# A change to a kernel

A Trainium2 kernel in raw Bass. Each change is traced through the code before it is run; then its result is given, and at the end why.

## The inputs

From the reference program:

~~~python
D_MODEL = 1024
BATCH = 1
SEQ = 512
DEPTH = 1
GRID_W = 64
CTX_LEN = 256
N_MIX_GROUPS = 4
D_GROUP = D_MODEL // N_MIX_GROUPS
D_MIX = N_MIX_GROUPS * D_GROUP
A_HEADS = 4
A_QK = 32
A_V = D_GROUP // A_HEADS
Q_BLOCK = 128
ROPE_BASE = 10000.0
B_HEADS = 4
B_DIM = D_GROUP // B_HEADS
WIN_R = 8
WIN_C = 16
POOL_SIZES = (2, 4, 8, 16)
POOL_CH = D_GROUP // len(POOL_SIZES)
HY_CH = D_GROUP
HY_ORDER = 2
HY_SHORT = 3
HY_BANDS = 16
HY_EMB = 1 + 2 * HY_BANDS
HY_HIDDEN = 64
HY_SIN_FREQ = 1.0
HY_MIN_DECAY = math.log(1e-2) / 1.5
HY_MAX_DECAY = math.log(1e-2) / 0.3
D_IN = 2 * A_HEADS * 2 * A_QK + A_HEADS * A_V + 3 * B_HEADS * B_DIM + D_GROUP + (HY_ORDER + 1) * HY_CH
N_EXPERTS = 16
N_EXPERT_GROUPS = 4
TOPK_GROUPS = 1
TOP_K = 2
D_EXPERT = 512
EPS = 1e-6
F32 = jnp.float32
DEPTH_2 = 2
N_META = 16
BLOCK = 128
META_PAD = BLOCK - N_META
RMS_EPS = 1e-6
NEG_INF = -1e30
LRU_WIDTH = D_MODEL // 2
LRU_HEADS = 8
LRU_BLOCK_W = LRU_WIDTH // LRU_HEADS
CONV_W = 4
LRU_C = 8.0
def setup_inputs(seed=0):
    out = dict(first_inputs(seed))
    for name, value in second_inputs(seed + 1).items():
        if name != "x":
            out[name + "_2"] = value
    return out
def setup_inputs(seed=0):
    import zlib
    import numpy as np
    out = dict(_drawn_inputs(seed))
    spreads = {}
    factors = {'a_lambda': 8.0,
     'b_rpb': 8.0,
     'mix_norm_ab_2': 3.708,
     'lru_b_a_2': 44.077,
     'lru_b_i_2': 32.54,
     'q_norm_2': 8.0,
     'k_norm_2': 8.0,
     'attn_sinks_2': 200.0,
     'mix_norm_ret_2': 75.863,
     'lru_conv_b_2': 4.927,
     'ffn_norm_2': 8.0}
    for name, (base, spread) in spreads.items():
        noise = np.random.default_rng([zlib.crc32(name.encode()), seed]).standard_normal(out[name].shape)
        drawn = base * np.exp(spread * noise) if base else spread * noise
        out[name] = jnp.asarray(drawn.astype(out[name].dtype))
    for name, factor in factors.items():
        out[name] = (out[name] * factor).astype(out[name].dtype)
    return out
~~~

## The kernel

This version passes the check below. Parts that the changes do not touch are left out, as marked.

~~~python
import math
from contextlib import ExitStack
import concourse.bass as bass
from concourse import mybir
ALU = mybir.AluOpType
ACT = mybir.ActivationFunctionType
AX_X = mybir.AxisListType.X
F32 = mybir.dt.float32
U32 = mybir.dt.uint32
I32 = mybir.dt.int32
P = 128
D = 1024
KT = D // P
S = 512
C = 256
META = 16
T2 = META + S
HALF2 = T2 // 2
NKEY = C + S
ST = S // P
NKT = NKEY // P
# ... lines 22 to 25 left out
EXPERTS = 16
# ... lines 27 to 39 left out
RING = 12
TILE = 1024
# ... lines 42 to 49 stand in the diff
    ("ret", 12 * RET_HEADS), ("ret_out", 16),
    ("ffn1", 2 * FFT + 24),
# ... lines 52 to 57 left out
START, N_TILES = {}, 0
for _name, _n in STREAM:
    START[_name] = N_TILES
# ... lines 61 to 73 left out
    at, out = 0, {}
# ... lines 75 to 79 left out
    def __init__(self, banks, order, after, released, order_step=0, free_step=0):
        self.bank, self.banks, self.order, self.after, self.released = banks[0], banks, order, after, released
        self.order_step, self.free_step = order_step, free_step
class Banks:
    def __init__(self):
        self.order = 0
# ... lines 86 to 88 left out
    def take(self, *banks):
        after = sorted({self.last[b] for b in banks if self.last[b] is not None})
        first = banks[0]
        self.releases[first] += 1
        p = Product(banks, self.order, after, self.releases[first])
        for b in banks:
            self.last[b] = (first, self.releases[first])
        self.order += 1
        return p
    def many(self, n, banks=tuple(range(8))):
        out = []
        for _ in range(n):
            out.append(self.take(banks[self.turn % len(banks)]))
            self.turn += 1
        return out
# ... lines 104 to 108 left out
        for bank in set(pattern):
# ... lines 110 to 140 left out
def plan():
# ... lines 142 to 144 left out
    r["f_h1"], r["f_h2"] = b.many(2, first_seven)
    r["f_h3"] = b.many(8, first_seven)
    r["x_sum"], r["ms_x"], r["f_sum"], r["f_norm"] = b.many(4, first_seven)
    r["f_spec"] = b.many(4, first_seven)
    r["mod1_rows"] = b.take(7)
# ... lines 150 to 172 stand in the diff
    def turned(s, kind):
        r["T", s, kind] = [b.take(5), b.take(6)]
    def weighed(s, kind):
        if s >= 0:
            r["PV", s, kind] = b.take(6)
    scores(0, "A")
    scores(0, "B")
    for s in range(len(STEPS)):
# ... lines 181 to 183 left out
        scores(s + 1, "B")
        turned(s, "B")
        if s % 2 == 1:
            r["out_1", s // 2] = b.take(7)
        weighed(s, "A")
# ... lines 189 to 206 stand in the diff
    r["before_jobs"] = b.settle()
    r["moe_out"] = b.many(8)
    r["ab_sum"], r["ms_ab"] = b.many(2)
# ... lines 210 to 262 left out
GROUPS = [(t, a) for t in range(5) for a in range(2)]
HALVES2 = [(0, HALF2), (HALF2, HALF2)]
QK_ORDER = [4, 0, 1, 2, 3]
# ... lines 266 to 283 left out
for _name, _n in (("ms_x", 1), ("ms_c", 1), ("ms_2", 1), ("ms_meta", 1), ("ms_ab", 1), ("ms_f", 1), ("qk_ms", 5),
                  (("ffn_ms", 0), 2), ("ms_ret", 2), (("ffn_ms", 1), 1)):
    _made += _n
# ... lines 287 to 298 stand in the diff
    c_off, c_n = offsets(CONST)
    f_off, f_n = offsets(FILTER)
    with ExitStack() as ctx:
        def sb(name, *shape):
            return ctx.enter_context(nc.sbuf_tensor(name, [P, *shape], F32))
        def sem(name):
            return ctx.enter_context(nc.semaphore(name))
        weights_and_work = sb("weights_and_work", RING * TILE + 23552)
        ring = weights_and_work[:, 0:RING * TILE].rearrange("p (r t) -> p r t", r=RING)
        arena = weights_and_work[:, RING * TILE:RING * TILE + 23552]
        x = sb("residual", KT, T2)
        h_flat = sb("normed", KT * NKEY)
# ... lines 311 to 315 left out
        ps = ctx.enter_context(nc.psum_tensor("products", [P, 8, 512], F32))
        h1 = h_flat[:, :].rearrange("p (k t) -> p k t", k=KT)
        h2 = h_flat[:, 0:KT * T2].rearrange("p (k t) -> p k t", k=KT)
        def par(name):
            o, n = s_off[name]
            return small[:, o:o + n]
# ... lines 322 to 324 left out
        def piece(of, at, *shape):
            n = math.prod(shape)
            v = of[:, at:at + n]
            if len(shape) == 2:
                v = v.rearrange("p (a b) -> p a b", a=shape[0])
            if len(shape) == 3:
                v = v.rearrange("p (a b c) -> p a b c", a=shape[0], b=shape[1])
            if len(shape) == 4:
                v = v.rearrange("p (a b c e) -> p a b c e", a=shape[0], b=shape[1], c=shape[2])
            return v
        con_flat = const[:, :]
        ident, ones, head_ones = con("ident"), con("ones"), con("head_ones")
# ... lines 337 to 339 left out
        silu_c = piece(tiny, 2, KT, 2)
        mod1 = piece(tiny, 18, 16, 2)
        gain1 = piece(tiny, 50, KT, 2)
        mod2 = tiny[:, 66:98]
# ... lines 344 to 365 left out
        ks = piece(arena, 2048, ST, 2, 256)
# ... lines 367 to 373 stand in the diff
        filt = piece(arena, 8192, ST, 2, 2, 256)
        diff = piece(arena, 12288, ST, 2, 256)
        arg = piece(arena, 14336, 3, S)
        sin1, sin2 = h_flat[:, 4736:5248], h_flat[:, 5248:5760]
        f_in = h_flat[:, 2048:2048 + f_n]
# ... lines 379 to 384 left out
        hy = piece(arena, 11276, 6, S)
        sig_t = piece(arena, 8192, 2, 2, 256)
        spec = piece(arena, 9216, 2, ST, 256)
        prod_t = piece(arena, 14348, 2, 2, 256)
# ... lines 389 to 395 stand in the diff
        pool_w = piece(arena, 17400, 2, P)
        aq = piece(arena, 0, 2, S)
        ak = piece(arena, 1024, 2, NKEY)
        bq = piece(arena, 2560, 2, S)
        bk = piece(arena, 3584, 2, NKEY)
        vals = piece(arena, 5120, NKT, 2, 256)
        o_tok = piece(arena, 8192, 2, 2, 256)
        prob_a = piece(arena, 9216, 2, NKEY)
        prob_b = arena[:, 10752:10752 + NKEY]
# ... lines 405 to 413 stand in the diff
        sq_a = piece(arena, 0, KT, T2)
        sq_2 = piece(arena, 17176, KT, S)
        mix_flat = mix[:, :, :].rearrange("p k t -> p (k t)")
        rows = piece(mix_flat, 0, ST, D)
        expert_w = [ring, piece(arena, 0, RING, TILE)]
# ... lines 419 to 439 left out
        zeros = h_flat[:, D:2 * D]
# ... lines 441 to 444 left out
        order, first, landing_e = (arena[:, a:a + EXPERTS] for a in (15640, 15656, 15672))
# ... lines 446 to 466 left out
        results = nc.dram_tensor("results", (2 * S + P, D), F32, kind="Internal").ap()
# ... lines 468 to 504 left out
        ret_t = [piece(mix_flat, 0, 4, HALF2), piece(h_flat, 4224, 4, HALF2), piece(mix_flat, 1056, 4, HALF2),
                 piece(mix_flat, 3168, 4, HALF2)]
        ret_sums = piece(arena, 14880, 2, 4, 512)
        part_r = [piece(arena, 22672, 3, HALF2), piece(h_flat, 5280, 3, HALF2)]
        out_t = [piece(arena, 8192 + 2048 * i, 8, S // 2) for i in range(3)]
# ... lines 510 to 517 stand in the diff
        act_step = sem("act_step")
        small_in, const_in, filter_in, x_in, ctx_in = (sem(n + "_in") for n in ("small", "const", "filter", "x", "ctx"))
        dft_in, att_in, swa_in, ret_in = (sem(n + "_in") for n in ("dft", "att", "swa", "ret"))
# ... lines 521 to 524 left out
        silu_ready = sem("silu_c_ready")
# ... lines 526 to 528 left out
        scaled = sem("h_scaled")
# ... lines 530 to 540 left out
        zero_set, results_zeroed, last_set = sem("zeros_set"), sem("results_zeroed"), sem("last_job_one_hot_set")
# ... lines 542 to 547 left out
        silu_out, hid_ready = sem("silu_ready"), sem("hidden_ready")
# ... lines 549 to 569 left out
        def bank(p, n=512):
            return ps[:, p.bank, 0:n]
# ... lines 572 to 579 left out
        def ready(eng, p, it=None):
            eng.wait_ge(done, plus(p.order + 1, p.order_step, it))
        def read(eng, p, it=None):
            eng.wait_ge(bank_free[p.bank], plus(p.released, p.free_step, it))
# ... lines 584 to 596 left out
        class Steps:
            def __init__(self, eng, step):
                self.eng, self.step, self.n, self.it, self.per = eng, step, 0, None, 0
            def link(self, ins):
                ins.then_inc(self.step, 1)
                self.n += 1
                self.eng.wait_ge(self.step, plus(self.n, self.per, self.it))
            def loop(self, it, per):
                self.it, self.per, self.first = it, per, self.n
            def end(self, turns):
                assert self.n - self.first == self.per, (self.n - self.first, self.per)
                self.n += self.per * (turns - 1)
# ... lines 609 to 626 stand in the diff
                    sp.wait_ge(sem_, value)
                sp.dma_start(ring[:, n % RING, :], d["weights"][n]).then_inc(landed[n % RING], 16)
            def stream(first, last):
                turns = (last - first) // RING
                if turns:
                    with sp.Fori(0, turns) as it:
                        for s in range(RING):
                            n = first + s
                            sem_, value = read_by(n - RING)
                            sp.wait_ge(sem_, it * RING + value)
                            sp.dma_start(ring[:, n % RING, :], d["weights"][it * RING + n]).then_inc(landed[n % RING], 16)
                for n in range(first + turns * RING, last):
                    load(n)
            before = START["ab_qk"]
            sp.dma_start(f_in[0:65, 0:FILTER_FIRST], d["filter"][0:65, 0:FILTER_FIRST]).then_inc(filter_in, 16)
            sp.wait_ge(small_in, 16)
            for n in range(RING):
                if n == 3:
                    sp.wait_ge(filter_rest_in, 16)
# ... lines 646 to 658 stand in the diff
                    sp.wait_ge(e_landed[slots[i]], 16)
                elif i < RING - 4:
                    sem_, value = read_by(before + i - RING)
# ... lines 662 to 681 left out
            with sp.Fori(2, EXPERTS) as it:
# ... lines 683 to 685 left out
                for i, s in enumerate(slots):
# ... lines 687 to 689 left out
                    sp.dma_start(weights_and_work[:, bass.ds(to + s * TILE, TILE)], d["experts"][e, i]).then_inc(e_landed[s], 16)
            sp.wait_ge(results_zeroed, 16 * 2 * ST)
            sp.wait_ge(y_stored, last * 16)
            for t in range(ST):
                for c in range(2):
                    at = (c * ST + t) * P
                    sp.dma_start(got[c][:, t, :], results[at:at + P, :]).then_inc(gathered[t], 16)
            sp.wait_ge(e_passed, n_jobs * EXPERT_TILES)
            for n in range(before, before + RING):
                sp.dma_start(ring[:, n % RING, :], d["weights"][n]).then_inc(landed[n % RING], 16)
# ... lines 700 to 702 left out
        def _(pool):
# ... lines 704 to 709 left out
            pool.dma_start(h1[:, :, 0:C], d["ctx"]).then_inc(ctx_in, 16)
            pool.dma_start(piece(arena, 4096, 4 * TILE), d["dft_half"]).then_inc(dft_in, 16)
            read(pool, r["f_spec"][-1])
            pool.wait_ge(conv_ready, 6)
# ... lines 714 to 733 stand in the diff
            def gather(job, before):
                pool.tensor_copy(gather_now, gather_i[:, job]).then_inc(passed, 1)
                waited(before)
                pool.indirect_dma_start(out=job_in, out_offset=None, in_=token_rows,
                                        in_offset=bass.IndirectOffsetOnAxis(ap=gather_now, axis=0)).then_inc(job_read, 16)
            def scatter(job, before):
                pool.tensor_copy(result_now, result_i[:, job]).then_inc(passed, 1)
                waited(before)
# ... lines 742 to 758 left out
            pool.wait_ge(results_zeroed, 16 * 2 * ST)
# ... lines 760 to 777 left out
            def v_weights(head):
                gain = par("norm_ret")
                for j in range(4):
                    n = START["ret"] + j
                    pool.wait_ge(landed[n % RING], 16 * (n // RING + 1 + head))
# ... lines 783 to 792 left out
        def _(pe):
            made = [0]
            tile_no = [0]
            def fill(p, it=None):
                for b, v in p.after:
                    pe.wait_ge(bank_free[b], plus(v, p.free_step, it))
            def finish(p, ins):
                assert p.order == made[0], (p.order, made[0])
                made[0] += 1
                ins.then_inc(done, 1)
            def weights(name, i, it=None):
                n = START[name] + i
                assert n == tile_no[0], (name, i, n, tile_no[0])
                tile_no[0] += 1
                pe.wait_ge(landed[n % RING], plus(16 * (n // RING + 1), 16, it))
                return ring[:, n % RING, :]
            def begin(ins):
                ins.then_inc(begun, 1)
            def linear(w, acts, products, pieces, before=None, it=None, tile_first=True):
                kt = w.shape[1]
                for j, (p, (at, n)) in enumerate(zip(products, pieces)):
                    fill(p, it)
                    for k in range(kt):
                        if before is not None and j == 0:
                            before(k)
                        m = pe.matmul(bank(p, n), w[:, k, :], acts[:, k, at:at + n], start=(k == 0), stop=(k == kt - 1))
                        if tile_first and j == 0 and k == 0:
                            begin(m)
                    finish(p, m)
            def k8(w):
                return w.rearrange("p (k m) -> p k m", k=KT)
# ... lines 824 to 837 left out
            def filters():
# ... lines 839 to 850 left out
                for i, p in enumerate(r["f_h3"]):
                    tt, half = i // 2, i % 2
# ... lines 853 to 876 left out
                w = dft_tile("dft_a")
# ... lines 878 to 880 left out
            def first_rows(first, last):
                p = r["mod1_rows"]
                if first == 0:
                    fill(p)
                    pe.wait_ge(silu_ready, 1)
                for i in range(first, last):
                    part, k = i % 2, i // 2
# ... lines 888 to 896 left out
            def group_sums(sq, p, n, base):
                fill(p)
                for k in range(KT):
                    pe.wait_ge(squares, base + k + 1)
                    o = 32 * (k % 4)
                    m = pe.matmul(ps[o:o + 32, p.bank, 0:n], ones[:, 0:32], sq[:, k, 0:n], start=(k < 4), stop=(k >= 4),
                                  skip_group_check=True)
                finish(p, m)
            def sum_groups(rows_, p, n, source):
# ... lines 906 to 911 stand in the diff
                for odd in range(2):
# ... lines 913 to 921 left out
            def modulation():
                w = dft_tile("dft_b")
# ... lines 924 to 927 left out
                for j in range(4):
                    m = pe.transpose(ps[:, p.bank, j * P:(j + 1) * P], mod_rows[:, j * P:(j + 1) * P], ident)
                finish(p, m)
# ... lines 931 to 940 stand in the diff
                            p = r["hy_t", o][2 * part + tt]
                            fill(p)
                            for c in range(2):
                                pe.wait_ge(folded, 4 * o + 2 * c + part + 1)
                                at = HALF * part + tt * P
                                m = pe.transpose(ps[:, p.bank, c * P:(c + 1) * P], fold[:, c, at:at + P], ident)
                            finish(p, m)
                def forward(o):
                    for kt in range(ST):
# ... lines 950 to 952 left out
                        for c in range(2):
                            part = (c + odd) % 2
# ... lines 955 to 976 left out
                sum_groups(c_rows, r["ms_c"], C, r["c_sum"])
# ... lines 978 to 986 left out
                inverse(1)
# ... lines 988 to 1008 stand in the diff
                    pe.wait_ge(att_in, 64)
                    pe.wait_ge(pooled, i + 1)
                    finish(p, pe.matmul(bank(p), pool_w[:, i, :], pool_y[:, i], start=True, stop=True))
# ... lines 1012 to 1018 left out
            def attentions():
                def scores(s, kind):
# ... lines 1021 to 1064 left out
                def out_1(s, i):
# ... lines 1066 to 1068 left out
                    if k == 0:
                        pe.wait_ge(landed[n % RING], 16 * (n // RING + 1))
# ... lines 1071 to 1096 left out
                for s in range(len(STEPS)):
# ... lines 1098 to 1102 left out
                    scores(s + 1, "B")
                    turn(s, "B")
                    out_1(s, 1)
                    weigh(s, "A")
# ... lines 1107 to 1125 stand in the diff
                for i in range(8):
                    if i % 2 == 0:
                        w = weights("w_out", i // 2).rearrange("p (m k c) -> p m k c", m=2, k=4)
                    p = r["w_out"][i]
                    fill(p)
                    for k in range(4):
                        m = pe.matmul(bank(p), w[:, i % 2, k], mix[:, k, 0:S], start=(k == 0), stop=(k == 3))
                        if i % 2 == 0 and k == 0:
# ... lines 1134 to 1142 stand in the diff
                    o = 32 * (k % 4)
                    pe.wait_ge(h_ready, 2 * KT + k + 1)
                    m = pe.matmul(ps[o:o + 32, p.bank, :], router_w[:, k, :], h2[:, k, 0:S], start=(k < 4), stop=(k >= 4),
                                  skip_group_check=True)
# ... lines 1147 to 1160 left out
                                  start=True, stop=True)
# ... lines 1162 to 1168 stand in the diff
                fill(p)
                pe.wait_ge(chosen, 1)
                pe.matmul(ps[:, p.bank, 0:(ST + 1) * EXPERTS], con("earlier"), picked.rearrange("p t e -> p (t e)"), start=True,
                          stop=False, skip_group_check=True)
# ... lines 1173 to 1187 left out
            def experts():
# ... lines 1189 to 1200 left out
                with pe.Fori(0, n_jobs) as it:
                    landing = pe.value_load(landing_i[0:1, bass.ds(it, 1)], min_val=16, max_val=16 * EXPERTS)
                    pe.wait_ge(job_turned, it * 2 + 2)
                    for side in range(2):
                        for pair in range(4):
                            s = slots[4 * side + pair]
                            pe.wait_ge(e_landed[s], landing)
                            for k in (2 * pair, 2 * pair + 1):
                                at = 512 * (k % 2)
                                for b in range(2):
                                    m = pe.matmul(ps[UNIT * b:UNIT * (b + 1), side, :], job_t[:, k, UNIT * b:UNIT * (b + 1)],
                                                  expert_w[b][:, s, at:at + 512], start=(k == 0), stop=(k == KT - 1),
                                                  skip_group_check=True)
# ... lines 1214 to 1216 left out
                    for half in range(2):
                        pe.wait_ge(hid_ready, it * 2 + half + 1)
# ... lines 1219 to 1221 left out
                    for k in range(4):
# ... lines 1223 to 1226 left out
                        for half in range(2):
                            for b in range(2):
                                m = pe.matmul(ps[UNIT * b:UNIT * (b + 1), 4 + half, :], hid_t[:, k, UNIT * b:UNIT * (b + 1)],
                                              expert_w[b][:, s, half * 512:(half + 1) * 512], start=(k == 0), stop=(k == 3),
                                              skip_group_check=True)
# ... lines 1232 to 1245 left out
                for k, p in enumerate(r["moe_out"]):
                    finish(p, pe.matmul(bank(p), job_out[:, k // 4, (k % 4) * P:(k % 4 + 1) * P], last_hot, start=False, stop=True,
                                        skip_group_check=True))
# ... lines 1249 to 1584 left out
        def _(act):
# ... lines 1586 to 1598 left out
            def copy(p, out, src, scale=1.0, it=None):
                ready(act, p, it)
                act.activation(out, src, ACT.Copy, scale=scale).then_inc(bank_free[p.bank], 1)
            def filters():
# ... lines 1603 to 1605 left out
                act.activation(silu_w[:, :, 0:2], par("c").rearrange("p (k v) -> p k v", k=KT), ACT.Silu).then_inc(silu_ready, 1)
# ... lines 1607 to 1637 left out
            def hyena():
# ... lines 1639 to 1642 left out
                def turned(o):
# ... lines 1644 to 1655 left out
                act.activation(rstd[:, T2:T2 + C], bank(p, C), ACT.Ln, bias=eps, scale=1.0 / 32).then_inc(bank_free[p.bank], 1)
                read(act, p)
                act.activation(rstd[:, T2:T2 + C], rstd[:, T2:T2 + C], ACT.Exp, scale=-0.5).then_inc(rstd_ready, 1)
# ... lines 1659 to 1661 left out
                for k in range(KT):
                    act.wait_ge(scaled, KT + k + 1)
                    act.activation(h1[:, k, 0:C], h1[:, k, 0:C], ACT.Identity, bias=mod1[:, k, 1:2]).then_inc(h_ready, 1)
            def projections():
# ... lines 1666 to 1671 stand in the diff
                for i in range(2):
                    copy(r["bq"][i], bq[:, i], bank(r["bq"][i]), DH ** -0.5)
                for i in range(2):
                    copy(r["bk"][2 * i], bk[:, i, C:], bank(r["bk"][2 * i]))
# ... lines 1676 to 1681 stand in the diff
                act.wait_ge(lam_arg, 1)
                act.activation(lam_t[:, 66:68], lam_t[:, 64:66], ACT.Exp).then_inc(lam_exp, 1)
                def exps(s, kind):
# ... lines 1685 to 1687 left out
                    act.wait_ge(max_a if kind == "A" else max_b, s + 1)
# ... lines 1689 to 1693 left out
                def turned(s, kind):
# ... lines 1695 to 1713 left out
                exps(0, "A")
# ... lines 1715 to 1717 left out
                    exps(s + 1, "A")
# ... lines 1719 to 1730 left out
            def router():
                squares_of(x[:, :, META:T2], sq_2, S, lambda k: read(act, r["w_out"][k]))
                root([r["ms_2"]], [(0, S)], rstd)
                for k in range(KT):
                    act.wait_ge(scaled, 2 * KT + k + 1)
                    act.activation(h2[:, k, 0:S], h2[:, k, 0:S], ACT.Identity, bias=mod2[:, 8 + k:9 + k]).then_inc(h_ready, 1)
# ... lines 1737 to 1742 left out
                act.activation(meta_sq, x[:, :, 0:META], ACT.Square, scale=D ** -0.5).then_inc(meta_squared, 1)
                act.wait_ge(gain_sq_set, 1)
                act.activation(gain_root, gain_sq, ACT.Ln, scale=1.0 / D).then_inc(gain_logs, 1)
# ... lines 1746 to 1748 left out
            def experts():
                act.wait_ge(jobs_ready, 1)
                n_jobs = act.value_load(n_jobs_i[0:1, 0:1], min_val=MIN_JOBS, max_val=MAX_JOBS)
                def turned(at, it):
# ... lines 1753 to 1979 left out
        def _(dve):
# ... lines 1981 to 1984 left out
            stt = dve.scalar_tensor_tensor
# ... lines 1986 to 1993 left out
            def norm(gain, src, dst, n, rs, sem_, root):
# ... lines 1995 to 2010 stand in the diff
                dve.memset(silu_w, 0.0)
# ... lines 2012 to 2015 left out
                dve.wait_ge(silu_ready, 1)
# ... lines 2017 to 2045 left out
                for k in range(KT):
                    tt_(h1[:, k, C:], x[:, k, META:T2], rstd[:, 0:S], ALU.mult).then_inc(scaled, 1)
            def mirrored(kt, c):
# ... lines 2049 to 2052 left out
                if c == 0:
                    stt(kc[:, kt], o, 0.5 / S, spec_e[:, kt, c], ALU.mult, ALU.add)
                    stt(kc[:, 2 + kt], o, -0.5 / S, spec_e[:, kt, c], ALU.mult, ALU.add).then_inc(bank_free[odd.bank], 1)
                else:
                    stt(ks[:, kt], o, 0.5 / S, spec_e[:, kt, c], ALU.mult, ALU.add)
                    stt(ks[:, 2 + kt], o, 0.5 / S, spec_e[:, kt, c], ALU.mult, ALU.subtract).then_inc(bank_free[odd.bank], 1)
            def modulation():
# ... lines 2060 to 2063 left out
                turned = ps[:, p.bank, :].rearrange("p (j g w) -> p g j w", j=4, g=4)[:, :, :, 0:2]
                add = bcast(par("ada_b")[:, 0:16].rearrange("p (g j) -> p g j", g=4), 3, 2)
                tt_(mod1.rearrange("p (g j) v -> p g j v", g=4), turned, add, ALU.add).then_inc(bank_free[p.bank], 1)
                read(dve, p)
                stt(gain1, mod1[:, 8:16], 1.0, bcast(par("norm1_g"), 2, 2), ALU.add, ALU.mult).then_inc(mod1_ready, 1)
                dve.wait_ge(mod1_ready, 1)
                for k in range(KT):
                    dve.wait_ge(scaled, k + 1)
                    ts(h1[:, k, C:], h1[:, k, C:], gain1[:, k, 0:1], mod1[:, k, 0:1], ALU.mult, ALU.add).then_inc(h_ready, 1)
                mirrored(1, 1)
                mirrored(1, 0)
            def hyena():
# ... lines 2076 to 2112 left out
                def gated(o):
                    for c, p in enumerate(r["hy_i", o]):
                        ready(dve, p)
                        stt(y_t, bank(p), conv_rs[:, 2 * o + c:2 * o + c + 1], skipped[:, c], ALU.mult, ALU.add).then_inc(bank_free[p.bank], 1)
# ... lines 2117 to 2134 left out
                dve.wait_ge(rstd_ready, ROOTS["ms_c"])
                for k in range(KT):
                    stt(h1[:, k, 0:C], h1[:, k, 0:C], gain1[:, k, 1:2], rstd[:, T2:T2 + C], ALU.mult, ALU.mult).then_inc(scaled, 1)
# ... lines 2138 to 2142 left out
            def projections():
# ... lines 2144 to 2180 left out
                al = par("a_lambda").rearrange("p (v c) -> p v c", v=4)
                link(tt_(lam_t[:, 0:64].rearrange("p (a c) -> p a c", a=2), al[:, 0:4:2], al[:, 1:4:2], ALU.mult))
# ... lines 2183 to 2188 stand in the diff
            def attentions():
# ... lines 2190 to 2203 left out
                def joined(s):
# ... lines 2205 to 2208 left out
                    stt(prob_a[:, 0], prob_a[:, 1], inv[:, 1:2], prob_a[:, 0], ALU.mult, ALU.add).then_inc(prob_ready, 1)
# ... lines 2210 to 2219 left out
                dve.memset(zeros, 0.0).then_inc(zero_set, 1)
# ... lines 2221 to 2223 left out
                maxima(0, "B")
# ... lines 2225 to 2231 stand in the diff
                        take_out(s // 2 - 1)
                    if s in OUT_AT:
                        head_norm(OUT_AT[s])
# ... lines 2235 to 2269 stand in the diff
                ts(gain_sq, gain_sq, EPS, None, ALU.add).then_inc(gain_sq_set, 1)
                tt_(gain_ab, par("final_g"), par("norm_ab"), ALU.mult)
                dve.memset(buffer_of[:, 0:EXPERTS // 2], 0.0)
                dve.memset(buffer_of[:, EXPERTS // 2:EXPERTS], float(RING * TILE))
                dve.memset(picked[:, ST], 0.0)
                dve.tensor_copy(router_w[:, :, 0:EXPERTS], par("router_w").rearrange("p (k e) -> p k e", k=KT))
# ... lines 2276 to 2282 stand in the diff
                shifted, e_, score, sel, gs, oh, tmp, selm, o1, o2 = (rt[j] for j in range(10))
# ... lines 2284 to 2324 left out
                link(tt_(col[10], col[8], col[9], ALU.add))
# ... lines 2326 to 2332 stand in the diff
                by_buffer = "p (h b) -> p b h"
# ... lines 2334 to 2361 left out
                for c in range(2):
                    half = slice(ST * c, ST * (c + 1))
                    tt_(slot_hot[:, half], bcast(lane, 1, ST), bcast(slot_of[:, half], 2, P), ALU.is_equal).then_inc(places, 1)
# ... lines 2365 to 2899 left out
    ones = np.ones((P, P))
# ... lines 2901 to 2920 left out
    on = (r < 16)[:, None]
# ... lines 2922 to 2957 left out
def lay_out(x, c, ctx, c_ctx, norm1_g, norm2_g, ada_w, ada_b, w_in, w_out, a_lambda, a_subln_g, b_rpb,
# ... lines 2959 to 2995 left out
    ada = ada0.reshape(KT, P, 6, TILE).transpose(2, 0, 1, 3).reshape(6 * KT, P, TILE)
    ada1 = alternate(ada[:KT], ada[KT:2 * KT])
    hy = tiles(w_in0[:, 1792:2560])
    mixers = np.concatenate([tiles(w_in0[:, a:a + 256]) for a in (0, 256, 768, 1024, 1536)])
    values = moving(np.concatenate([w_in0[:, 512:768], w_in0[:, 1280:1536]], 1))
# ... lines 3001 to 3008 left out
    ab_tiles = np.concatenate([tiles(ab[:, 0:1024]), tiles(ab[:, 1024:1536][:, q_cols]), tiles(ab[:, 1536:1664])])
    ab_v = tiles(ab[:, 1664:1792])
# ... lines 3011 to 3028 left out
                  tiles(ret[:, 1024 + h * 256:1280 + h * 256]), tiles(ret[:, 4096 + h * 512:4608 + h * 512])]
# ... lines 3030 to 3039 stand in the diff
        assert parts[name].shape == (n, P, TILE), (name, parts[name].shape)
    weights = np.concatenate([parts[name] for name, _ in STREAM], 0)
    small = {
        "c": np.stack([rows(np.asarray(c)[0]), rows(c_ctx)], 2), "norm1_g": rows(norm1_g), "norm2_g": rows(norm2_g),
# ... lines 3044 to 3094 left out
~~~

## The check

Each version is built for the chip and then run in the instruction-level simulator with its race detector on. The run must end, and the outputs must be finite and agree with the reference within bounds. A version can fail by a data race, a semaphore race, a deadlock, NaN or inf, wrong values, a read of memory that it has not written, or a refusal by the build. The simulator fills memory that was never written with NaN and refuses most reads of bytes that still belong to an earlier tile.

## Change 1, to the kernel above

~~~diff
--- before.py
+++ after.py
@@ -42,8 +42,7 @@
 STREAM = [
     ("mod1_a", 11), ("dft_a", 1),
     ("mod1_b", 5), ("dft_b", 1),
-    ("hyena", 6), ("mixers", 10), ("values", 4),
-    ("mod2", 36),
+    *((name, n) for i in range(16) for name, n in ((f"first_{i}", 1), (f"mod2_{i}", 2))), ("values", 4), ("out_1", 4),
     ("w_out", 4),
     ("ab_qk", 5), ("ab_values", 1), ("ab_x", 4), ("lru_gates", 1), ("ab_gate", 4), ("ab_out", 8),
     ("ffn0", 2 * FFT + 24),
@@ -150,23 +149,29 @@
     r["f_spec"] += b.many(2, first_seven)
     r["mod1"], = b.many(1, first_seven)
     r["f_spec"] += b.many(2, first_seven)
-    r["hy"] = b.many(3)
-    r["c_sum"], = b.many(1)
-    r["hy_t", 0] = b.many(4)
-    r["hy"] += b.many(1)
-    r["ms_c"], = b.many(1)
-    r["hy_f", 0] = b.many(4)
-    r["hy"] += b.many(1)
-    r["hy_i", 0] = b.many(2)
-    r["hy"] += b.many(1)
-    r["hy_t", 1] = b.many(4)
-    r["aq"] = b.many(1)
-    r["hy_f", 1] = b.many(4)
-    r["aq"] += b.many(1)
-    r["hy_i", 1] = b.many(2)
-    for name, n in (("ak", 4), ("rope", 4), ("bq", 2), ("bk", 4), ("pool", 2), ("v", NKT),
-                    ("pool_w", 2)):
-        r[name] = b.many(n)
+    first_six = tuple(range(6))
+    def six(n):
+        return b.many(n, first_six)
+    r["hy"] = six(3)
+    r["c_sum"], = six(1)
+    r["hy_t", 0] = six(4)
+    r["hy"] += six(1)
+    r["ms_c"], = six(1)
+    r["hy_f", 0] = six(4)
+    r["hy"] += six(1)
+    r["hy_i", 0] = six(2)
+    r["hy"] += six(1)
+    r["hy_t", 1] = six(4)
+    r["aq"] = six(1)
+    r["hy_f", 1] = six(4)
+    r["aq"] += six(1)
+    r["mod2_rows"] = [b.take(7)]
+    r["hy_i", 1] = six(2)
+    for name, n in (("ak", 4), ("rope", 4), ("bq", 2), ("bk", 4), ("pool", 2)):
+        r[name] = six(n)
+    r["mod2_rows"].append(b.take(6))
+    r["v"] = six(NKT)
+    r["mod2"], r["pool_w"] = six(2), six(2)
     def scores(s, kind):
         if s < len(STEPS):
             r["scores", s, kind] = b.take(0, 1, 2) if kind == "A" else b.take(3, 4)
@@ -189,18 +194,14 @@
         if s in OUT_AT:
             r["OT", OUT_AT[s]] = [b.take(5), b.take(6)]
     weighed(len(STEPS) - 1, "B")
-    r["mod2"] = [b.take(0)]
     r["OT", ST - 1] = [b.take(5), b.take(6)]
     b.turn = 1
     r["w_out"] = b.many(8)
-    r["mod2"] += b.many(1)
     r["ms_2"], = b.many(1)
-    r["mod2"] += b.many(1)
     r["router"], = b.many(1)
     r["rows"] = b.many(1)
     r["logits"], = b.many(1)
     r["rows"] += b.many(7)
-    r["mod2"] += b.many(1)
     r["rank"], = b.many(1)
     r["slots"], = b.many(1)
     r["ms_meta"], = b.many(1)
@@ -287,12 +288,8 @@
     ROOTS[_name] = _made
 MIXED_1 = 2
 MIXED_2 = MIXED_1 + 4
-def mod2_tile(j):
-    return 2 * (j % 2) + j // 16, j // 2 % 8
-def mod2_at(j):
-    return START["mod2"] + j + j // 8 + 1
 def out_1_at(m):
-    return START["mod2"] + 9 * (m // 2)
+    return START["out_1"] + m // 2
 def two_blocks(nc, d):
     r = plan()
     s_off, s_n = offsets(SMALL)
@@ -367,7 +364,8 @@
         dft_in_t = piece(arena, 4096, 2, 2, S)
         dft_out_t = piece(arena, 6144, 2, ST, HALF)
         spec_e = piece(arena, 17656, 2, 2, 2, 256)
-        silu_w = piece(arena, 19704, KT, 32)
+        silu_w = piece(arena, 16912, KT, 32)
+        mod2_rows = piece(arena, 8192, 2, S)
         mod_rows = arena[:, 19960:19960 + S]
         sq_c = piece(arena, 20480, KT, C)
         sq_x = piece(arena, 0, KT, S)
@@ -389,7 +387,7 @@
         y_t = piece(arena, 16396, S)
         fold = piece(arena, 15372, 2, S)
         skipped = hy[:, 0:2]
-        half_skip = piece(arena, 16908, 2, 2)
+        half_skip = piece(arena, 17168, 2, 2)
         bias = piece(arena, 17656, HEADS, 15, GRID)
         rope_a = piece(arena, 21496, 2, S)
         pool_inv = piece(arena, 22520, 2, S)
@@ -405,9 +403,6 @@
         prob_t = piece(arena, 12288, 2, NKT, P)
         raw_a = piece(mix[:, :, :].rearrange("p k t -> p (k t)"), 0, 4, S)
         o_sq = arena[:, 13824:13824 + 256]
-        part_out = [arena[:, a:a + S] for a in [14080 + S * m for m in range(6)] + [21496, 21496 + S]]
-        acc2 = piece(h_flat, 2 * D, 4, TILE)
-        mod_term = h_flat[:, 0:D]
         pool_u = piece(arena, 9216, 2, S + 16)
         pool_s = [piece(arena, 10272 + 1056 * i, 2, S + 16) for i in range(4)]
         pool_y = piece(arena, 9216 + 1056 * 5, 2, S)
@@ -510,8 +505,6 @@
         out_sums = [piece(arena, 14880, 4, TILE), piece(mix_flat, 0, 4, TILE)]
         landed = [sem(f"weights_in_{i}") for i in range(RING)]
         begun = sem("tile_begun")
-        mod_read = sem("modulation_tiles_read")
-        mod_scaled, mod_added = sem("pool_modulation_scaled"), sem("pool_modulation_added")
         done = sem("products_done")
         bank_free = [sem(f"bank_free_{i}") for i in range(8)]
         dve_step = sem("dve_step")
@@ -609,18 +602,13 @@
                 self.it, self.per = None, 0
         @block.sync
         def _(sp):
-            first_end = START["hyena"]
-            mod2, mod2_end = START["mod2"], START["mod2"] + 36
+            first_end, out_1 = START["first_0"], START["out_1"]
             def read_by(t):
-                if t < mod2:
+                if t < out_1:
                     return begun, t + 2
-                if t < mod2_end:
-                    part, j = (t - mod2) // 9, (t - mod2) % 9 - 1
-                    if j < 0:
-                        return done, r["out_1", 2 * part + 1].order + 1
-                    j += 8 * part
-                    return (mod_added, j // 2 + 1) if j % 2 else (mod_read, j // 2 + 1)
-                return begun, t - 36 + 3
+                if t < out_1 + 4:
+                    return done, r["out_1", 2 * (t - out_1) + 1].order + 1
+                return begun, t - 4 + 3
             def load(n):
                 if n >= RING:
                     sem_, value = read_by(n - RING)
@@ -646,13 +634,10 @@
                 load(n)
             for n in range(RING, first_end + RING):
                 load(n)
-            stream(first_end + RING, mod2 + RING)
-            for n in range(mod2 + RING, before):
-                load(n)
-                if n == mod2 + RING + 9:
-                    sp.wait_ge(zero_set, 1)
-                    for i in range(2 * ST):
-                        sp.dma_start(results[i * P:(i + 1) * P, :], zeros).then_inc(results_zeroed, 16)
+            stream(first_end + RING, before)
+            sp.wait_ge(zero_set, 1)
+            for i in range(2 * ST):
+                sp.dma_start(results[i * P:(i + 1) * P, :], zeros).then_inc(results_zeroed, 16)
             slots = [(before + i) % RING for i in range(EXPERT_TILES)]
             def first_of(e, i):
                 if e:
@@ -714,20 +699,6 @@
             pool.wait_ge(scaled, 2 * KT)
             for to, name in ((bias, "bias"), (rope_a, "rope_a"), (pool_inv, "pool_inv"), (pool_w, "pool_w")):
                 pool.dma_start(to, d[name]).then_inc(att_in, 16)
-            pool.wait_ge(silu_ready, 1)
-            ready(pool, r["scores", 0, "A"])
-            for j in range(1, 32, 2):
-                n = mod2_at(j)
-                part, k = mod2_tile(j)
-                w = ring[:, n % RING, :]
-                pool.wait_ge(landed[n % RING], 16 * (n // RING + 1))
-                if k == 0:
-                    pool.tensor_scalar(acc2[:, part], w, silu_c[:, k, 0:1], None, ALU.mult).then_inc(mod_added, 1)
-                else:
-                    pool.tensor_scalar(mod_term, w, silu_c[:, k, 0:1], None, ALU.mult).then_inc(mod_scaled, 1)
-                    pool.wait_ge(mod_scaled, j // 2 - part + 2)
-                    pool.tensor_tensor(acc2[:, part], acc2[:, part], mod_term, ALU.add).then_inc(mod_added, 1)
-                pool.wait_ge(mod_added, j // 2 + 1)
             def waited(before):
                 pool.wait_ge(passed, before)
                 pool.tensor_tensor(pool_turn, ones[:, 0:1], ones[:, 0:1], ALU.mult).then_inc(passed, 1)
@@ -906,6 +877,22 @@
                 fill(p)
                 read(pe, source)
                 finish(p, pe.matmul(bank(p, n), ones, rows_, start=True, stop=True))
+            def first_tile(i):
+                return k8(weights(f"first_{i}", 0))
+            def second_rows(i):
+                p, k = r["mod2_rows"][i // KT], i % KT
+                if k == 0:
+                    fill(p)
+                for part in range(2):
+                    w = weights(f"mod2_{i}", part)
+                    for half in range(2):
+                        o = 32 * (2 * part + half)
+                        m = pe.matmul(ps[o:o + 32, p.bank, :], silu_w[:, k, :], w[:, 512 * half:512 * (half + 1)], start=(k == 0),
+                                      stop=(k == KT - 1), skip_group_check=True)
+                        if half == 0:
+                            begin(m)
+                if k == KT - 1:
+                    finish(p, m)
             def dft_tile(name):
                 return weights(name, 0).rearrange("p (c t k) -> p c t k", c=2, t=ST)
             def spectra(kt, c, w):
@@ -931,10 +918,12 @@
                 spectra(1, 0, w)
             def hyena():
                 def tile(i):
-                    linear(k8(weights("hyena", i)), h1, [r["hy"][i]], [(C, S)],
+                    linear(first_tile(i), h1, [r["hy"][i]], [(C, S)],
                            before=(lambda k: pe.wait_ge(h_ready, k + 1)) if i == 0 else None)
+                    second_rows(i)
                 def query(i):
-                    linear(k8(weights("mixers", i)), h1, [r["aq"][i]], [(C, S)])
+                    linear(first_tile(6 + i), h1, [r["aq"][i]], [(C, S)])
+                    second_rows(6 + i)
                 def turned(o):
                     for part in range(2):
                         for tt in range(2):
@@ -988,21 +977,31 @@
             def projections():
                 pe.wait_ge(h_ready, 2 * KT)
                 for i in range(2):
-                    linear(k8(weights("mixers", 2 + i)), h1, r["ak"][2 * i:2 * i + 2], [(C, S), (0, C)])
+                    linear(first_tile(8 + i), h1, r["ak"][2 * i:2 * i + 2], [(C, S), (0, C)])
+                    second_rows(8 + i)
                 for i in range(4):
                     p = r["rope"][i]
                     fill(p)
                     read(pe, r["aq"][i] if i < 2 else r["ak"][2 * (i - 2)])
                     finish(p, pe.matmul(bank(p), con("swap_a"), raw_a[:, i], start=True, stop=True))
                 for i in range(2):
-                    linear(k8(weights("mixers", 4 + i)), h1, [r["bq"][i]], [(C, S)])
+                    linear(first_tile(10 + i), h1, [r["bq"][i]], [(C, S)])
+                    second_rows(10 + i)
                 for i in range(2):
-                    linear(k8(weights("mixers", 6 + i)), h1, r["bk"][2 * i:2 * i + 2], [(C, S), (0, C)])
+                    linear(first_tile(12 + i), h1, r["bk"][2 * i:2 * i + 2], [(C, S), (0, C)])
+                    second_rows(12 + i)
                 for i in range(2):
-                    linear(k8(weights("mixers", 8 + i)), h1, [r["pool"][i]], [(C, S)])
+                    linear(first_tile(14 + i), h1, [r["pool"][i]], [(C, S)])
+                    second_rows(14 + i)
                 w = [weights("values", j).rearrange("p (k n) -> p k n", k=2) for j in range(4)]
                 for t in range(NKT):
                     token_major(r["v"][t], lambda k, t=t: h1[:, k, t * P:(t + 1) * P], w, P, t == NKT - 1)
+                for i, p in enumerate(r["mod2"]):
+                    fill(p)
+                    read(pe, r["mod2_rows"][i])
+                    for j in range(4):
+                        m = pe.transpose(ps[:, p.bank, j * P:(j + 1) * P], mod2_rows[:, i, j * P:(j + 1) * P], ident)
+                    finish(p, m)
                 for i in range(2):
                     p = r["pool_w"][i]
                     fill(p)
@@ -1107,19 +1106,8 @@
                     if s in OUT_AT:
                         feature_major(OUT_AT[s])
                 weigh(len(STEPS) - 1, "B")
-                modulation_2(0, (0,))
-                tile_no[0] += 36
+                tile_no[0] += 4
                 feature_major(ST - 1)
-            def modulation_2(j, parts):
-                p = r["mod2"][j]
-                fill(p)
-                pe.wait_ge(mod_read, 16)
-                pe.wait_ge(mod_added, 16)
-                for n, part in enumerate(parts):
-                    for i in range(8):
-                        m = pe.matmul(ps[:, p.bank, 8 * n + i:8 * n + i + 1], acc2[:, part, i * P:(i + 1) * P], ones[:, 0:1],
-                                      start=True, stop=True)
-                finish(p, m)
             def first_out():
                 for p in r["OT", ST - 1]:
                     read(pe, p)
@@ -1134,9 +1122,7 @@
                             begin(m)
                     finish(p, m)
             def router():
-                modulation_2(1, (2,))
                 summed_square(sq_2, [r["ms_2"]], [(0, S)], 1)
-                modulation_2(2, (1,))
                 p = r["router"]
                 fill(p)
                 for k in range(KT):
@@ -1162,7 +1148,6 @@
                 finish(p, m)
                 for i in range(1, 2 * ST):
                     turn_rows(i)
-                modulation_2(3, (3,))
                 ranks()
             def ranks():
                 p = r["rank"]
@@ -1666,6 +1651,7 @@
                 for i in range(2):
                     copy(r["aq"][i], raw_a[:, i], bank(r["aq"][i]), 32 ** -0.5)
                 act.wait_ge(mixed, 2)
+                copy(r["mod2_rows"][0], mod2_rows[:, 0], bank(r["mod2_rows"][0]))
                 for i in range(2):
                     copy(r["ak"][2 * i], raw_a[:, 2 + i], bank(r["ak"][2 * i]))
                     copy(r["ak"][2 * i + 1], ak[:, i, 0:C], bank(r["ak"][2 * i + 1], C))
@@ -1676,6 +1662,7 @@
                     copy(r["bk"][2 * i + 1], bk[:, i, 0:C], bank(r["bk"][2 * i + 1], C))
                 for i in range(2):
                     copy(r["pool"][i], pool_u[:, i, 8:8 + S], bank(r["pool"][i]))
+                copy(r["mod2_rows"][1], mod2_rows[:, 1], bank(r["mod2_rows"][1]))
                 for t in range(NKT):
                     copy(r["v"][t], vals[:, t], bank(r["v"][t]).rearrange("p (a c) -> p a c", a=2))
             def attentions():
@@ -1995,16 +1982,6 @@
                 dve.wait_ge(rstd_ready, ROOTS[root])
                 for k in range(KT):
                     stt(dst[:, k, 0:n], src[:, k, 0:n], gain[:, k:k + 1], rs, ALU.mult, ALU.mult).then_inc(sem_, 1)
-            def mod2_term(j):
-                n = mod2_at(j)
-                part, k = mod2_tile(j)
-                w, acc = ring[:, n % RING, :], acc2[:, part]
-                dve.wait_ge(landed[n % RING], 16 * (n // RING + 1))
-                if k == 0:
-                    ts(acc, w, silu_c[:, k, 0:1], None, ALU.mult).then_inc(mod_read, 1)
-                else:
-                    dve.wait_ge(mod_read, j // 2)
-                    stt(acc, w, silu_c[:, k, 0:1], acc, ALU.mult, ALU.add).then_inc(mod_read, 1)
             def filters():
                 dve.memset(eps, EPS)
                 dve.memset(eps_squared, EPS * EPS)
@@ -2183,6 +2160,12 @@
                 dve.tensor_reduce(lam_t[:, 64:66], lam_t[:, 0:64].rearrange("p (a c) -> p a c", a=2), AX_X, ALU.add)\
                     .then_inc(lam_arg, 1)
                 link(ts(sub_g, par("subln_g"), 1.0 - LAM_INIT, None, ALU.mult))
+                for i, p in enumerate(r["mod2"]):
+                    ready(dve, p)
+                    turned = ps[:, p.bank, :].rearrange("p (j g w) -> p g j w", j=4, g=4)[:, :, :, 0:1]
+                    add = par("ada_b")[:, 16 + 16 * i:32 + 16 * i].rearrange("p (g j) -> p g j", g=4).unsqueeze(3)
+                    tt_(mod2[:, 16 * i:16 * i + 16].rearrange("p (g j) -> p g j", g=4).unsqueeze(3), turned, add, ALU.add)\
+                        .then_inc(bank_free[p.bank], 1)
                 for i, p in enumerate(r["pool_w"]):
                     ready(dve, p)
                     ts(mix[:, 4 + i, 0:S], bank(p), par("pool_scale")[:, i:i + 1], None, ALU.mult).then_inc(bank_free[p.bank], 1)
@@ -2225,7 +2208,9 @@
                 def take_out(m):
                     p = r["out_1", m]
                     ready(dve, p)
-                    dve.tensor_copy(part_out[m], bank(p)).then_inc(bank_free[p.bank], 1)
+                    read(dve, r["mod2"][0])
+                    xm = x[:, m, META:T2]
+                    stt(xm, bank(p), mod2[:, m:m + 1], xm, ALU.mult, ALU.add).then_inc(bank_free[p.bank], 1)
                 for s in range(len(STEPS)):
                     joined(s)
                     if s % 2 == 0 and s > 0:
@@ -2235,35 +2220,23 @@
                     maxima(s + 1, "A")
                     if s % HEADS == 0 and s > 0:
                         head_squares(s // HEADS - 1)
-                    mod2_term(2 * s)
                     read(dve, r["scores", s, "B"])
                     dve.reciprocal(row_inv[:, s % 2, 2:3], row_sum[:, s % 2, 2:3]).then_inc(inv_b, 1)
                     maxima(s + 1, "B")
                 take_out(7)
                 head_squares(ST - 1)
                 head_norm(ST - 1)
-            def modulation_2(j, parts):
-                p = r["mod2"][j]
-                ready(dve, p)
-                for n, part in enumerate(parts):
-                    ins = tt_(mod2[:, 8 * part:8 * part + 8], ps[:, p.bank, 8 * n:8 * n + 8],
-                              par("ada_b")[:, 16 + 8 * part:24 + 8 * part], ALU.add)
-                ins.then_inc(bank_free[p.bank], 1)
-                read(dve, p)
             def first_out():
-                modulation_2(0, (0,))
+                read(dve, r["out_1", 7])
                 for i, p in enumerate(r["w_out"]):
                     xi = x[:, i, META:T2]
-                    if i == 0:
-                        read(dve, r["out_1", 7])
-                    link(stt(xi, part_out[i], mod2[:, i:i + 1], xi, ALU.mult, ALU.add))
                     ready(dve, p)
                     stt(xi, bank(p), mod2[:, i:i + 1], xi, ALU.mult, ALU.add).then_inc(bank_free[p.bank], 1)
                     if i > 0:
                         add_square(sq_2, i - 1, 2 * KT, S)
                 add_square(sq_2, KT - 1, 2 * KT, S)
             def router():
-                modulation_2(1, (2,))
+                read(dve, r["mod2"][1])
                 link(stt(gain2, mod2[:, 16:24], 1.0, par("norm2_g"), ALU.add, ALU.mult))
                 link(dve.memset(router_w, 0.0))
                 link(tt_(gain_sq, par("final_g"), par("final_g"), ALU.mult))
@@ -2276,7 +2249,6 @@
                 link(tt_(part_sum, ident[:, 0:EXPERTS], ident[:, 32:32 + EXPERTS], ALU.add))
                 for o in (64, 96):
                     link(tt_(part_sum, part_sum, ident[:, o:o + EXPERTS], ALU.add))
-                modulation_2(2, (1,))
                 norm(gain2, x[:, :, META:T2], h2, S, rstd[:, 0:S], scaled, "ms_2")
                 p = r["logits"]
                 ready(dve, p)
@@ -2326,7 +2298,6 @@
                 link(dve.reciprocal(col[11], col[10]))
                 for c in range(2):
                     link(tt_(gate_c[:, c], col[8 + c], col[11], ALU.mult))
-                modulation_2(3, (3,))
                 p = r["rank"]
                 ready(dve, p)
                 count, end = (rt[16][:, j] for j in range(2))
@@ -3030,10 +3001,13 @@
     ro = np.asarray(ret_w_out_2)[0]
     ro = tiles(ro).reshape(KT, P, 2, TILE).transpose(0, 2, 1, 3).reshape(16, P, TILE)
     out_2, out_1 = (tiles(w_out0)[:, :, a:a + 512].reshape(4, 2, P, 512).transpose(0, 2, 1, 3).reshape(4, P, TILE) for a in (0, 512))
-    mod2 = np.stack([ada[16 + 8 * mod2_tile(j)[0] + mod2_tile(j)[1]] for j in range(32)]).reshape(4, 8, P, TILE)
-    mod2 = np.concatenate([out_1[:, None], mod2], 1).reshape(36, P, TILE)
-    parts = {"mod1_a": ada1[:11], "dft_a": k["dft"][:1], "mod1_b": ada1[11:], "dft_b": k["dft"][1:], "hyena": hy[[4, 5, 0, 1, 2, 3]], "mixers": mixers, "values": values,
-             "mod2": mod2, "w_out": out_2, "ab_qk": ab_tiles[[8 + i for i in QK_ORDER]], "ab_values": ab_v,
+    first_tiles = np.concatenate([hy[[4, 5, 0, 1, 2, 3]], mixers])
+    interleaved = {}
+    for i in range(16):
+        at = 16 * (i // KT) + 16 + i % KT
+        interleaved[f"first_{i}"], interleaved[f"mod2_{i}"] = first_tiles[i:i + 1], ada[[at, at + KT]]
+    parts = {"mod1_a": ada1[:11], "dft_a": k["dft"][:1], "mod1_b": ada1[11:], "dft_b": k["dft"][1:], **interleaved, "values": values,
+             "out_1": out_1, "w_out": out_2, "ab_qk": ab_tiles[[8 + i for i in QK_ORDER]], "ab_values": ab_v,
              "ab_x": ab_tiles[0:4], "lru_gates": gates, "ab_gate": ab_tiles[4:8], "ab_out": ab_o, "ffn0": ffn[0], "ret": np.concatenate(heads), "ret_out": ro,
              "ffn1": ffn[1]}
     for name, n in STREAM:
~~~

### Trace

1. The hunks, in order.
- STREAM: "hyena", "mixers" and "mod2" become 16 times (first_i, 1 tile; mod2_i, 2 tiles), then values 4, out_1 4.
- plan: six banks for the hyena and mixer products; mod2_rows on banks 7 and 6; mod2 becomes two products before pool_w; four late mod2 products go.
- out_1_at, arena pieces: silu_w to 16912, half_skip to 17168, new mod2_rows at 8192; part_out, acc2, mod_term go.
- Semaphores mod_read, mod_scaled, mod_added go.
- SP: read_by, one stream up to `before`, zeroing of results moved after it.
- Pool: its modulation loop goes.
- PE: second_rows after every first tile, two transposing products, tile_no += 4.
- ACT: two copies into mod2_rows.
- DVE: mod2 from PSUM, take_out adds into x, first_out and router lose modulation_2.
- Host: interleaved parts.

2. Do the tile numbers agree? 11+1+5+1 = 18 = first_0. 16·3 = 48 gives values at 66, out_1 at 70, w_out at 74, ab_qk at 78. PE takes first_i, mod2_i parts 0 and 1, then values, then `tile_no[0] += 4`. The `weights` assertion is met. On the host `ada[[at, at + KT]]` for i=0 is rows 16 and 24, for i=7 rows 23 and 31, for i=8 rows 32 and 40, for i=15 rows 39 and 47. These are modulation parts 0,1 and then 2,3, with k = i % 8. Shapes are (1,P,TILE) and (2,P,TILE), which fit the assertion.

3. Can the ring hang or be overwritten early? `stream(30, 78)` has turns = 48 // 12 = 4 and no remainder. At it=0, s=0 it waits for read_by(18), begun 20; at it=2, s=5, tile 59 needs t=47, begun 49; the last, tile 77, needs t=65, begun 67. All t are below 70, so one semaphore serves the loop. Each tile of second_rows begins once (`if half == 0: begin(m)`). The next tile's begin proves this tile's second half done, since the Trainium skill's TensorE page has matmuls complete in program order. For w_out, `begun, t - 4 + 3` replaces `t - 36 + 3`; the tiles without a begin fell from 36 to 4. Consistent.

4. Do products finish in plan order? query(1) follows hy_f 1: aq[1], then second_rows(7), whose k == 7 finishes mod2_rows[0], then hy_i 1. Pool[1] is followed by second_rows(15), then v, mod2, pool_w. The plan lists the same order. Bank 7 was last taken by mod1_rows, and bank 6 by filter products; `fill` waits for both. No six-bank product touches the open groups.

5. Is the accumulation legal? For k=0 four matmuls use start=True on rows 0, 32, 64, 96; up to k=7 they add. The zero region on the PSUM page is one bank by the written quadrants, so the four groups do not clear each other. All 128 partitions by 512 columns are written before ACT copies them.

6. Is the transposed layout right? Row 32g holds part g//2, half g%2. Transposed chunk j gives mod2 column 4g+j = 8·part + 4·half + j. The view `p g j w` with w=0 takes the first condition, and the bias slice is 16+16i to 32+16i. Values agree.

7. Does something overwrite silu_w, 16912 to 17168, before second_rows(15)? y_t ends at 16908, half_skip is 17168 to 17172, pool_w begins at 17400 and sq_2 at 17176. The old place would have fallen under bias (17656 to 21496). Arena pieces at lines 344 to 365 and 379 to 384 are left out. PE had waited for silu_ready in first_rows.

8. mod2_rows, 8192 to 9216, lies on sig_t. ACT's copy waits for done of mod2_rows[0], which PE finishes after forward(1), the last reader. vals ends at 8192 and pool_u starts at 9216. PE reads after `read(pe, r["mod2_rows"][i])`. o_tok comes later, behind attention products. Closed.

9. Is x ordered? take_out waits for its product and `read(dve, r["mod2"][0])`, then updates x[:, m]. first_out waits for `r["out_1", 7]`; bank 7's count covers every earlier update. ACT's bias mod2[:, 8+k] follows `scaled`, raised by DVE after it waited for mod2[0]. Columns 16 to 31 are covered by `read(dve, r["mod2"][1])`.

10. The moved zeroing. SP now waits for zero_set after loading tile 77, then issues eight DMAs reading `zeros = h_flat[:, D:2 * D]`. zero_set depends only on DVE's early memset, so no hang. Who overwrites those bytes? `norm(gain2, x[:, :, META:T2], h2, ...)` writes h2 in h_flat[0:4224]; k=2 writes from 1056 to 1568, inside 1024 to 2048. What orders this write after the DMA reads?

11. The old order. The zero DMAs were issued after load n = mod2+21, and loads mod2+22 to mod2+39 followed on SP's queue, the w_out tiles among them. PE waits for landed of those tiles, DVE waits for the w_out products, then norm runs. By the DMA page, a later descriptor completing on an engine's queue means an earlier one has finished reading; so the w_out landings covered the zero reads.

12. The new order. Tiles 74 to 77 are issued before the zeros. After them SP issues expert tiles, whose e_landed is awaited by PE in experts(), after the router. Between the memset and norm, the printed DVE lines (loop, first_out, router up to norm) wait for scores, out_1, w_out, mod2 and rstd_ready; none for results_zeroed. Its printed waits are Pool's, before its first scatter, and SP's, before the gather; neither precedes norm. Bodies such as head_norm and three lines after the memset are left out, so a wait there cannot be excluded.

13. Other removals. Pool's modulation block took its own waits with it; the gathers keep `waited(before)` and `passed`. Late banks shift by up to three turns, each with its own `after`; settle is left out.

14. Weighing. Stream counts, banks, layouts and semaphores close. The open place is the DMA read of zeros against DVE's write of h2: the queue order that protected it is gone and no printed wait replaces it. The likely result is an unordered pair reported by the race detector; an unseen wait would make it pass.

Verdict before the run: it fails with a data race (chance of passing: 45 in 100).

### Result

The version failed with a data race.

~~~text
RaceCondition: Single-core race (core 0)
WRITE(normed) without proper synchronization with prior op READ(normed) that updates results_zeroed to 128, but this WRITE only waited on results_zeroed >= 0. The prior op is SDMA packets on HWDGE queue of SP (qSPDynamicHW) engines 0,1,2,3,4,5,6,7,8,9,10,11,12,13,14,15 (#86 on engine 0).
Prior Instruction I-236 :  SP DMACopy out=[dt.float32@results_set+917504:[[1024, 128], [1, 1024]]] in=[dt.float32@normed_set+1024:[[6144, 128], [1, 1024]]] queue=qSPDynamicHW mode=Copy oob_is_err=True cce_op=AluOpType.bypass single_packet=False ant_dge_precooked=True  update:S[results_zeroed]+=16
Current Instruction I-9308 : DVE TensorScalarPtr out=[dt.float32@normed_set+528:[[6144, 128], [1, 512]]] in=[dt.float32@residual_set+544:[[4224, 128], [1, 512]], dt.float32@tiny_set+99:[[648, 128], [1, 1]], dt.float32@rstd_set:[[784, 128], [1, 512]]] op0=AluOpType.mult reverse0=False op1=AluOpType.mult reverse1=False apply_transpose=False is_tensor_scalar_addr=False is_scalar_tensor_tensor=True is_tensor_tensor_scan=False negate_second_output=False  update:S[h_scaled]++1
~~~

## Trying a fix

Steps 10 to 12 found it: I-236 is the eighth zero copy, reading `normed` from 1024, and I-9308 is `norm` writing k=1 from 528 to 1040, before step 10's k=2. DVE needs `results_zeroed` at 128 before that write; waiting there keeps the moved copies.

~~~diff
--- before.py
+++ after.py
@@ -2250,4 +2250,5 @@
                 for o in (64, 96):
                     link(tt_(part_sum, part_sum, ident[:, o:o + EXPERTS], ALU.add))
+                dve.wait_ge(results_zeroed, 16 * 2 * ST)
                 norm(gain2, x[:, :, META:T2], h2, S, rstd[:, 0:S], scaled, "ms_2")
                 p = r["logits"]
~~~

Eight copies add 16 each, so 128 means that every read of `zeros` has ended before any write of h2; ACT and PE inherit the order through `scaled`. SP issues the copies after tile 77, whose load waits only for begun 67, and after zero_set, so no cycle shows. A later place that also leaned on the removed Pool waits or on the old queue order, perhaps in left-out lines, remains the main risk. Chance of passing: 82 in 100.

The patched version passed the check.

The run confirms the added wait: it cures the order. The patched version was not run on a chip. It asks for more than the ended reads, since 128 also means that the eight writes into `results` landed, and gives up an overlap of those copies with `norm`. Issuing the copies before the `w_out` loads would restore the old cover, but no run tried that.

## Why change 1 failed

By the Trainium skill's DMA page, within one queue of one DMA engine a later packet's write comes after an earlier packet's read. So PE's wait for the `w_out` landings covered the reads of `zeros` until the move; afterwards no landing that `norm` depends on follows the copies in the queue, and DVE did not wait for `results_zeroed`. On a chip the order is equally absent, so a late read could copy normed values into `results`. Whether such a row reaches an output rests on left-out lines.

The trace in hindsight. Step 10 asked the deciding question, and steps 11 and 12 answered it; these three hold. The result settles the doubt in step 12: the omitted bodies, `head_norm` among them, hold no wait that orders this pair.

Step 4's "bank 6 by filter products" is doubtful: if the turn starts at 0 and lines 142 to 144 take no bank, `mod1` is the 21st product on `first_seven` and the last on bank 6; `fill` waits for its release either way. Step 4 also ran over left-out lines of `hyena`.

The patched version passed, so in the simulator the points of steps 7, 8 and 13, which rested partly on left-out lines (arena pieces, the last reader of `sig_t`, `settle`), did not turn into faults.

To carry over. When DMAs that read a scratch area move later in an issue queue, find which later loads' landings used to prove their reads finished before the area's next writer. If no landing that the writer depends on still follows them on the same rings, the writer needs another order, such as a wait on their own completion semaphore.
